# A change to a kernel

A Trainium2 kernel in raw Bass. Each change is traced through the code before it is run; then its result is given, and at the end why.

## The inputs

From the reference program:

~~~python
D_MODEL = 1024
BATCH = 1
SEQ = 512
DEPTH = 4
N_MIXERS = 3
SB_HEAD_DIM = 128
SB_HEADS = D_MODEL // SB_HEAD_DIM
DIFF_HALF_DIM = 128
DIFF_HEADS = D_MODEL // (2 * DIFF_HALF_DIM)
MEM_HEAD_DIM = 64
MEM_HEADS = 4
MEM_LEN = 256
MEM_WIDTH = MEM_HEADS * MEM_HEAD_DIM
MIX_WIDTH = D_MODEL
IN_WIDTH = 3 * MIX_WIDTH + MEM_WIDTH
OUT_IN_WIDTH = MIX_WIDTH + MEM_WIDTH
CONV_WIDTH = 3
D_FF = -(-8 * D_MODEL // (3 * 256)) * 256
BLOCK_Q = 128
N_DIFF = (DEPTH + 1) // 3
N_CONV = DEPTH // 3
NORM_EPS = 1e-6
HEAD_NORM_EPS = 1e-5
LAMBDA_STD = 0.1
DEPTH_2 = 1
D_A = D_MODEL
SGU_CHUNK = 128
SGU_GROUPS = 8
RWKV_HEAD = 64
D_B = D_MODEL
N_HEADS_B = D_B // RWKV_HEAD
LORA_W = _lora_dim(1.8, 0.5)
LORA_A = _lora_dim(1.8, 0.5)
LORA_G = _lora_dim(0.6, 0.8)
C_B = 3 * D_B + LORA_W + LORA_A + LORA_G
P_TOTAL = 2 * D_A + C_B + 2 * D_MODEL
D_FF_2 = 4 * D_MODEL
LN_EPS = 1e-5
GN_EPS = 64e-5
_first_inputs = second_inputs
_narrow_inputs = second_inputs
def setup_inputs(seed=0):
    out = dict(first_inputs(seed))
    for name, value in second_inputs(seed + 1).items():
        if name != "x":
            out[name + "_2"] = value
    return out
def setup_inputs(seed=0):
    import zlib
    import numpy as np
    out = dict(_drawn_inputs(seed))
    spreads = {}
    factors = {}
    for name, (base, spread) in spreads.items():
        noise = np.random.default_rng([zlib.crc32(name.encode()), seed]).standard_normal(out[name].shape)
        drawn = base * np.exp(spread * noise) if base else spread * noise
        out[name] = __import__('jax').numpy.asarray(drawn.astype(out[name].dtype))
    for name, factor in factors.items():
        out[name] = (out[name] * factor).astype(out[name].dtype)
    return out
~~~

## The kernel

This version passes the check below. Parts that the changes do not touch are left out, as marked.

~~~python
import math
from contextlib import ExitStack
import numpy as np
import concourse.bass as bass
from concourse import mybir
F32 = mybir.dt.float32
F32R = mybir.dt.float32r
ALU = mybir.AluOpType
ACT = mybir.ActivationFunctionType
AX = mybir.AxisListType
S = 512
D = 1024
KT = D // 128
DEPTH = 4
# ... lines 15 to 18 left out
C_RWKV = 2048
C_LORA = C_RWKV + 3072
C_GATE = 2048 + 3360
NSLOT = 2
HOP = 150.0
BUSY = "busy"
USZ = 2048
# ... lines 26 to 32 stand in the diff
    f = np.arange(128)[None, :]
    c[:, K_IDENT:K_IDENT + 128] = p == f
    c[:, K_ONES:K_ONES + 128] = 1.0
    c[:, K_MEAN:K_MEAN + 128] = 1.0 / D
    c[:, K_BONES:K_BONES + 128] = p // 64 == f // 64
    c[:, K_NTRI:K_NTRI + 128] = -(p >= f).astype(np.float32)
    c[:, K_NONE:K_NONE + 128] = -1.0
    s, t = p % 64, np.arange(64)[None, :]
# ... lines 41 to 47 stand in the diff
        c[:, K_LEV + 64 * n:K_LEV + 64 * n + 64] = (s // (2 * b) == t // (2 * b)) & (t // b == s // b + 1)
    c[:, K_EYE:K_EYE + 64] = s == t
    c[:, K_SCAN:K_SCAN + 512] = (np.arange(512) % 64 != 0)[None, :]
# ... lines 51 to 53 left out
def length(ap):
    return int(np.prod(ap.shape[1:]))
def latest(clock, toks):
    t = 0.0
    for x in toks:
        if isinstance(x, list):
            t = max(t, latest(clock, x))
# ... lines 61 to 69 stand in the diff
                continue
            if isinstance(t, list):
                self.wait(*t)
                continue
            key, val = t
            if self.seen.get(key, 0) < val:
                self.seen[key] = val
                self.prog.append(("wait", key, val))
    def put(self, fns, *toks):
# ... lines 79 to 85 stand in the diff
        self.n += 1
        tok = (self.name, self.n)
        if timed:
            self.put(fns, *toks)
            self.clock[tok] = self.t
# ... lines 91 to 97 stand in the diff
        return (self.name, self.n) if self.n else None
def mm(out, l, r, start, stop, skip=False):
    return (lambda e: e.matmul(out, l, r, start=start, stop=stop, skip_group_check=skip),
            length(out) * (0.417 if r.dtype == F32R else 1.667))
def tp(out, in_, ident):
    return lambda e: e.transpose(out, in_, ident), length(out) * 1.667
# ... lines 104 to 111 stand in the diff
    if op1 is None:
        return lambda e: e.tensor_scalar(out, a, s1, None, op0), 70 + 1.05 * length(out)
# ... lines 114 to 119 stand in the diff
    def __init__(self, nc, d, psum, at, plan):
        self.nc, self.d, self.P, self.plan = nc, d, psum, plan
        self.clock = {}
        self.pe, self.act, self.dve, self.pool, self.sp = [Queue(n, self.clock) for n in ("pe", "act", "dve", "pool", "sp")]
        self.units, self.used, self.nsplit, self.locked = [], 0, 0, False
        self.slot_free, self.fetched, self.ready, self.cnt = {}, {}, {}, {}
        self.bfree = [None] * 8
        self.gb, self.lb = [0, 1, 2, 3], 0
        self.m = at
    def run(self, *chains):
        live = [[0.0, n, g, False] for n, g in enumerate(chains)]
        while live:
            c = min(live, key=lambda x: x[:2])
            try:
                r = next(c[2])
            except StopIteration:
                live.remove(c)
                for x in live:
                    if x[3]:
                        x[0], x[3] = c[0], False
                continue
            c[3] = r is BUSY
            if r is BUSY:
                c[0] = max(c[0], min(x[0] for x in live if not x[3])) + 1.0
            else:
                c[0] = self.pe.t if r is None else latest(self.clock, [r])
    def dma(self, dst, src, key, *toks):
        self.sp.wait(*toks)
        self.cnt[key] = self.cnt.get(key, 0) + 16
        self.sp.prog.append(("do", lambda e: e.dma_start(dst, src), key, 16))
        return (key, self.cnt[key])
    def fetch(self, i):
        if i < len(self.plan):
            W, k0, kc, c0, w = self.plan[i]
            s, n = i % NSLOT, kc * w
            src = self.d[W[0]][W[1], k0 * 128:(k0 + kc) * 128, c0:c0 + w].rearrange("(k p) n -> p k n", p=128)
            self.fetched[i] = self.dma(self.m["raw"][s][:, 0:n].rearrange("p (k n) -> p k n", n=w), src, f"w{s}",
                                       self.ready.get(i - NSLOT))
    def presplit(self, i):
        if i < self.nsplit or i >= len(self.plan):
            return
        self.nsplit += 1
        s, n = i % NSLOT, self.plan[i][2] * self.plan[i][4]
        raw, hi, lo = self.m["raw"][s], self.m["hi"][s], self.m["lo"][s]
        t = self.fetched[i]
        th = self.act.op(act(hi[:, 0:n], raw[:, 0:n], ACT.Copy), t, self.slot_free.get(s), timed=False)
        tl = self.dve.op(tt(lo[:, 0:n], raw[:, 0:n], hi[:, 0:n].bitcast(F32), ALU.subtract), t, th, timed=False)
        self.ready[i] = [th, tl]
        self.fetch(i + NSLOT)
    def unit(self, W, k0, kc, c0, w):
# ... lines 170 to 179 stand in the diff
        return (self.m["hi"][s][:, 0:n].rearrange("p (k n) -> p k n", n=w),
                self.m["lo"][s][:, 0:n].rearrange("p (k n) -> p k n", n=w), self.ready.get(i), s)
    def bank(self, b):
        return self.P[:, b, :]
# ... lines 184 to 186 left out
    def gemm_t(self, parts, c0, ncols, post, width=256, banks=None, after=None):
        for cg in range(c0, c0 + ncols, width):
# ... lines 189 to 194 left out
            for pi, (W, k0, kc, H, L, a0, dep) in enumerate(parts):
                hi, lo, rdy, s = self.unit(W, k0, kc, cg, width)
                n = H.shape[-1]
                for mi, mo in enumerate(mts):
                    o = self.bank(bs[mi])[:, 0:n]
                    for k in range(kc):
                        first, last = pi == 0 and k == 0, pi == len(parts) - 1 and k == kc - 1
# ... lines 202 to 221 left out
    def gemm_n(self, W, c0, ncols, H, L, ntok, post, dep, after=None):
        for cg in range(c0, c0 + ncols, 256):
            while self.locked:
                yield BUSY
            self.locked = True
            hi, lo, rdy, s = self.unit(W, 0, KT, cg, 256)
            done = []
            for b2 in range(ntok // 2):
                b = self.lbank()
                for h in range(2):
                    t = 2 * b2 + h
                    o = self.bank(b)[:, 256 * h:256 * h + 256]
                    for k in range(KT):
                        ah, al = H[:, k, 128 * t:128 * t + 128], L[:, k, 128 * t:128 * t + 128]
                        g = [mm(o, ah, lo[:, k, :], k == 0, False), mm(o, al, hi[:, k, :], False, False),
                             mm(o, ah, hi[:, k, :], False, k == KT - 1)]
                        w = [rdy, dep[k], self.bfree[b]]
                        if k == KT - 1:
                            tok = self.pe.op(g, *w)
                        else:
                            self.pe.put(g, *w)
                        yield None
                done.append((b, tok))
            self.slot_free[s] = tok
            while after and not after():
                yield BUSY
            for b2, (b, tok) in enumerate(done):
                self.bfree[b] = post(b2, cg - c0, self.bank(b), tok)
            self.locked = False
    def barrier(self):
        toks = [q.last() for q in (self.pe, self.act, self.dve, self.pool)]
        for q in (self.pe, self.act, self.dve, self.pool):
# ... lines 254 to 262 stand in the diff
        o = self.bank(b)[:, 0:n]
        sqf = [None, None]
        for k in range(KT):
            sq = m["scr"][:, k % 2, 0:n]
            t = self.act.op(act(sq, x[:, k, :], ACT.Square), sqf[k % 2])
            sqf[k % 2] = self.pe.op(mm(o, m["c"][:, K_MEAN:K_MEAN + 128], sq, k == 0, k == KT - 1), t, self.bfree[b])
        rs = m["R"][:, 0:n]
        self.bfree[b], tr = self.rsqrt(rs, o, 1.0, 0, sqf[(KT - 1) % 2])
        toks, free = [], [None, None]
        for k in range(KT):
            g = m["v"][:, gc + k:gc + k + 1]
            dst = out(k)
            if isinstance(dst, tuple):
                y = m["scr"][:, 2 + k % 2, 0:n]
                t = self.dve.op(stt(y, x[:, k, :], g, rs, ALU.mult, ALU.mult), tr, free[k % 2])
                th = self.act.op(act(dst[0], y, ACT.Copy), t)
                free[k % 2] = self.dve.op(tt(dst[1], y, dst[0].bitcast(F32), ALU.subtract), th)
                toks.append(free[k % 2])
            else:
                toks.append(self.dve.op(stt(dst, x[:, k, :], g, rs, ALU.mult, ALU.mult), tr))
# ... lines 283 to 315 stand in the diff
        th = self.act.op(act(hi, src, ACT.Copy), *toks)
        return self.dve.op(tt(lo, src, hi.bitcast(F32), ALU.subtract), th, *toks)
    def load(self):
        m, d = self.m, self.d
        lds = []
        rows = m["rows"]
        z = self.pool.op(lambda e: e.memset(rows[:, :, :], 0.0))
# ... lines 323 to 333 stand in the diff
            put(0, 104 + j, d[n][0])
        put(0, 108, d["g_diff_head"][0])
        for j, n in enumerate(("g_mix_2", "w0_2", "a0_2", "k_k_2", "k_a_2", "r_k_2", "ln_x_w_2", "ln_x_b_2", "g_ffn_2")):
            put(1, 8 * j, d[n][0])
        put(1, 72, d["g_final_2"])
        for j in range(2):
# ... lines 340 to 350 stand in the diff
        self.bfree[0] = self.dve.op(cp(m["v"][:, :], self.P[:, 0, 0:384]), t)
        self.act.wait(self.bfree[0])
        for k in range(KT):
            b = 1 + k % 4
            g = [tp(self.P[:, b, 128 * i:128 * i + 128], m["xn"][:, i, 128 * k:128 * k + 128], ident) for i in range(4)]
            t = self.pe.op(g, tx, self.bfree[b])
            self.bfree[b] = t = self.act.op(act(m["x"][:, k, :], self.bank(b), ACT.Copy), t)
            self.norm_tile(k, 0, t)
        for k in range(KT):
# ... lines 360 to 363 left out
        for q in (self.pe, self.act, self.dve, self.pool):
            q.wait(tk)
        st, v = m["st"], m["v"]
# ... lines 367 to 374 left out
        self.barrier()
    def memory(self):
        m = self.m
        toks = self.rms(m["memT"], MEM, 88, lambda k: (m["memH"][:, k, :], m["memL"][:, k, :]))
        for i in range(DEPTH):
            W = ("w_mem_kv", i)
            kv = m["kvs"][:, i, :]
# ... lines 382 to 385 left out
            def vals(b2, c, o, tok, kv=kv, done=done):
                done.append(self.act.op(act(kv[:, 512:1024], o, ACT.Copy), tok))
                return done[-1]
# ... lines 389 to 391 left out
    def mem_attn(self, i, B):
        m, st, ident = self.m, self.m["st"], self.m["c"][:, K_IDENT:K_IDENT + 128]
# ... lines 394 to 399 left out
        for h in range(4):
# ... lines 401 to 410 left out
            te = self.act.op([act(p[:, q, :], sc[:, q, :], ACT.Exp, 0.125, nb[:, q:q + 1], l[:, q:q + 1]) for q in range(4)],
# ... lines 412 to 425 left out
            tv = self.pe.op([mm(o, vm[:, 256 * j + 64 * h:256 * j + 64 * h + 64], pT[:, j, :], j == 0, j == 1, True)
# ... lines 427 to 443 left out
    def attn_out(self, i, banks):
        m = self.m
        W = ("w_o", i)
# ... lines 447 to 449 left out
        T = {8: self.tmo[0], 9: self.tmo[1]}
# ... lines 451 to 454 left out
    def qkv(self, i):
        m = self.m
        W = ("w_in", i)
        part = [(W, 0, KT, m["aH"], m["aL"], 0, self.hn)]
        yield from self.mem_q(part)
        for g in range(4):
            while g >= 2 and g - 2 not in self.hdone:
                yield BUSY
            old = self.hdone.get(g - 2)
            done = []
            def to(name, scale):
                def post(mt, o, tok):
                    dst = m[name][:, 2 * (g % 2) + mt, :]
                    done.append(self.dve.op(stt(dst, o, scale, m["R"][:, :], ALU.mult, ALU.mult), tok, self.R, old))
                    return done[-1]
                return post
            def vals(b2, c, o, tok):
                t = self.act.op([act(m["vn"][:, g % 2, 2 * b2 + j, :], o[:, 256 * j:256 * j + 256], ACT.Copy,
                                     m["rc"][:, 2 * b2 + j:2 * b2 + j + 1]) for j in range(2)], tok, self.R, old)
                done.append(t)
                return t
            yield from self.gemm_t(part, 256 * g, 256, to("q", 128 ** -0.5))
            yield from self.gemm_t(part, D + 256 * g, 256, to("k", 1.0))
            yield from self.gemm_n(W, 2 * D + 256 * g, 256, m["aH"], m["aL"], 4, vals, self.hn)
            self.hready[g] = done
        yield from self.attn_out(i, None)
    def mix_guard(self, h):
        return self.tmo if h >= 4 else None
    def stick(self, u, B):
# ... lines 484 to 488 left out
        A = m["sA"][u]
# ... lines 490 to 546 left out
    def diff(self, u, B):
        m, st, c = self.m, self.m["st"], self.m["c"]
        ident = c[:, K_IDENT:K_IDENT + 128]
        ds, dT = m["ds"][u], m["dT"][u]
        tv = ty = tr = None
        while self.next < 4:
# ... lines 553 to 595 left out
            for f in range(2):
                o = self.bank(B + f)
                tv = self.pe.op([mm(o[:, 128 * j:512], m["vn"][:, par, j, 128 * f:128 * f + 128],
# ... lines 599 to 610 left out
            for f in range(2):
                y = ds[:, f, :]
                t1 = self.dve.op(stt(y, y, m["v"][:, 108 + f:109 + f], rs, ALU.mult, ALU.mult), t)
# ... lines 614 to 616 left out
    def conv(self, i):
        m = self.m
        W = ("w_in", i)
        part = [(W, 0, KT, m["aH"], m["aL"], 0, self.hn)]
        v, R = m["v"], m["R"][:, :]
        yield from self.mem_q(part)
        z = self.dve.op(lambda e: e.memset(m["cu"][:, :, 0:2], 0.0))
        free = [None] * 2
        tc = {}
        for mp in range(4):
            def gate_c(mt, o, tok):
                t = self.dve.op(tt(m["cc"][:, mt, :], o, R, ALU.mult), tok, free[mt])
                tc[mt] = self.pool.op((lambda e: e.tensor_tensor(m["cc"][:, mt, :], m["cc"][:, mt, :], R, ALU.mult), 1100.0), t)
# ... lines 630 to 660 left out
    def ffn(self, W1, W2, chunks, up0, post_gate, post_up, last):
        m = self.m
        part = [(W1, 0, KT, m["aH"], m["aL"], 0, self.hn)]
        self.tokh = {}
        end = sum(chunks[-1])
        c = 0
        for f0, n in chunks:
            while c < min(f0 + n + 2, end):
                if post_gate:
                    yield from self.gemm_t(part, 128 * c, 256, post_gate, after=self.known)
                yield from self.gemm_t(part, up0 + 128 * c, 256, lambda mt, o, tok, c=c: post_up(c, mt, o, tok),
                                       after=self.known)
# ... lines 673 to 684 left out
    def first(self):
# ... lines 686 to 689 left out
        sg, yy, R = m["scr"][:, 0:2, :], m["scr"][:, 2:4, :], m["R"][:, :]
        for i in range(DEPTH):
            kind = i % 3
            self.hcount = {}
            if kind == 2:
                self.mixed_tok, self.tmo, self.tmq = {}, [None, None], None
                self.run(self.norm(), self.conv(i), self.mem_attn(i, 5))
            else:
                self.gb = [0, 1]
                self.hready, self.hdone, self.next, self.mixed_tok, self.tmo, self.tmq = {}, {}, 0, {}, [None, None], None
                head = (self.stick, self.diff)[kind]
# ... lines 701 to 707 stand in the diff
                w = sg[:, mt, :]
                t = self.dve.op(tt(w, o, R, ALU.mult), tok, self.R, sgf[mt])
                ta = self.act.op(act(w, w, ACT.Silu), t)
                tg[mt] = self.pool.op((lambda e: e.tensor_tensor(w, w, R, ALU.mult), 1100.0), ta)
                return t
            def up(c, mt, o, tok):
                y = yy[:, mt, :]
                sgf[mt] = t = self.dve.op(tt(y, o, sg[:, mt, :], ALU.mult), tok, tg[mt], hf[mt])
                hf[mt] = self.tokh[c + mt] = self.split(y, m["bH"][:, (c + mt) % 16, :], m["bL"][:, (c + mt) % 16, :], t)
                return t
# ... lines 718 to 760 stand in the diff
        vec = lambda j: v[:, 128 + 8 * j + p:129 + 8 * j + p]
        P4 = self.P[:, 4 * u:4 * u + 4, :]
        bk = lambda j: P4[:, j, :]
        old, tok, lx, lw = list(end[u]), {}, m["lx"], A["lw"]
# ... lines 765 to 769 left out
        key = f"lora{u}"
        self.dma(lw[0:64, 0, :], d["w_lora_w_2"][0, :, sl], key, old)
        self.dma(lw[64:128, 0, :], d["a_lora_w_2"][0, :, sl], key)
        self.dma(lw[:, 1, :], d["g_lora_w_2"][0, 0:128, sl], key)
# ... lines 774 to 780 stand in the diff
        tw_ = self.pe.op(mm(bk(1), lw[0:64, 0, :], lx[0:64, 0, :], True, True), tw, tl, free(1))
        ta_ = self.pe.op(mm(bk(2), lw[64:128, 0, :], lx[64:128, 0, :], True, True), free(2))
        yield None
        t1 = self.act.op(act(A["lwd"], bk(1), ACT.Sigmoid, 1.0, vec(1)), tw_, old)
        free(1, t1)
        t2 = self.act.op(act(A["aa"], bk(2), ACT.Sigmoid, 1.0, vec(2)), ta_)
        free(2, t2)
        t1 = self.dve.op(ts(A["lwd"], A["lwd"], -math.exp(-0.5), None, ALU.mult), t1)
        tcs = self.dve.op((lambda e: e.tensor_tensor_scan(A["cs"], c[:, K_SCAN:K_SCAN + 512], A["lwd"], 0.0,
                                                          ALU.mult, ALU.add), 1200.0), t1)
        tg_ = self.pe.op([mm(bk(3), lw[:, 1, :], lx[:, 1, :], True, False),
                          mm(bk(3), lw[0:32, 2, :], lx[0:32, 2, :], False, True)], free(3))
        t3 = self.act.op(act(A["g"], bk(3), ACT.Copy), tg_)
        free(3, t3)
        yield None
        S0, S1, S2 = A["S0"], A["S1"], A["S2"]
        tk = self.dve.op(ts(A["kk"], A["k"], vec(3), None, ALU.mult), tok["k"])
        tq = self.act.op(act(S0, A["kk"], ACT.Square), tk)
        yield tq
        tq = t = self.pe.op(mm(bk(2), bones, S0, True, True), tq, free(2))
# ... lines 801 to 807 stand in the diff
        yield None
        tv = self.pe.op([tp(bk(3)[:, 128 * q:128 * q + 128], A["v"][:, 128 * q:128 * q + 128], ident) for q in range(4)],
                        tok["v"], free(3))
        yield from proj("r", 0, 0)
        nat = A["nat"]
        free(3, self.act.op(act(nat[:, 3, :], bk(3), ACT.Copy), tv))
        t = self.dve.op(stt(S2, A["r"], vec(5), A["k"], ALU.mult, ALU.mult), tk2, tok["r"])
        KR = A["KR"]
        ch = lambda x: x.rearrange("p (n t) -> p n t", t=64)
        t0 = self.dve.op(tt(S0, A["cs"], A["lwd"], ALU.subtract), tcs, tq, tk)
        yield t
        t = self.pe.op(mm(bk(2), bones, S2, True, True), t, free(2))
        te = self.act.op(act(S0, S0, ACT.Exp), t0)
# ... lines 821 to 833 left out
        for n, (src, t) in enumerate(((KR[:, 0, :], tK), (nb, tN), (kd, tX))):
# ... lines 835 to 867 left out
        for h in range(2):
            t0 = self.dve.op(tt(h8(q8(T))[:, h], q8(P4[:, h, 0:256]), low0, ALU.mult), t, tX)
# ... lines 870 to 885 left out
        at = lambda x: (lambda h, q: x[:, 256 * h + 64 * q:256 * h + 64 * q + 64])
# ... lines 887 to 891 left out
        for n in range(1, 6):
# ... lines 893 to 900 left out
            if n < 5:
                t2 = self.pe.op(blocks(2, at(Z), at(U)), tU, tZ, free(2))
# ... lines 903 to 959 left out
        O, Q = A["r"], A["k"]
        t = self.act.op(act(qef(O)[:, :, 0, :], qef(bk(2))[:, :, 0, :], ACT.Copy), to)
        free(2, t)
        t1 = self.dve.op(cp(qef(O)[:, :, 1, :], qef(bk(3))[:, :, 1, :]), to)
# ... lines 964 to 969 left out
        tq = self.act.op(act(Q, O, ACT.Square), t)
# ... lines 971 to 974 left out
        tr, t = self.rsqrt(Q, bk(1), 1.0 / 64, 2, t)
        free(1, tr)
        t = self.dve.op(stt(O, O, vec(6), Q, ALU.mult, ALU.mult), t)
        t = self.dve.op(stt(O, O, vec(7), A["v"], ALU.add, ALU.add), t)
# ... lines 979 to 993 stand in the diff
                    t = self.dve.op(tt(y, o, m["scr"][:, mt, :], ALU.mult), tok, tg[mt])
# ... lines 995 to 1069 stand in the diff
        rr, yy, R = m["scr"][:, 0:2, :], m["scr"][:, 2:4, :], m["R"][:, :]
        rf, hf = [None] * 2, [None] * 2
        def up(c, mt, o, tok):
            r, y = rr[:, mt, :], yy[:, mt, :]
            tr = self.dve.op(tt(r, o, R, ALU.mult), tok, self.R, rf[mt])
            rf[mt] = t = self.dve.op(stt(y, r, 0.0, r, ALU.max, ALU.mult), tr, hf[mt])
            hf[mt] = self.tokh[c + mt] = self.split(y, m["bH"][:, (c + mt) % 16, :], m["bL"][:, (c + mt) % 16, :], t)
            return tr
# ... lines 1078 to 1094 stand in the diff
        self.second()
def memory_map(nc):
    pos = [(int(nc.sbuf_base) + 63) // 64 * 64]
    m = {}
    def at(name, shape, dt=F32, off=None):
        n = 4 * int(np.prod(shape))
        o = pos[0] if off is None else off
        if off is None:
            pos[0] += (n + 63) // 64 * 64
        m[name] = nc.alloc_sbuf_tensor_at(name, [128] + list(shape), dt, offset=o)
        return o
# ... lines 1106 to 1110 left out
    for n in ("raw", "hi", "lo"):
        m[n] = [m[f"{n}{i}"] for i in range(NSLOT)]
    aH = at("aH", [10, S], F32R)
    aL = at("aL", [10, S], F32R)
    big = at("bH", [16, S], F32R)
    bL = at("bL", [16, S], F32R)
    at("c", [K_END])
# ... lines 1118 to 1128 stand in the diff
    at("memn", [2, D], off=big + 16384)
    at("memT", [KT, MEM], off=big + 24576)
    at("rows", [3, 128], off=big + 32768)
    at("memH", [KT, MEM], F32R, off=big + 40960)
    at("memL", [KT, MEM], F32R, off=big + 49152)
    at("kvs", [DEPTH, 1024], off=big)
    at("mixH", [8, S], F32R, off=big)
    at("mixL", [8, S], F32R, off=big + 16384)
    at("mp", [4, 256], off=big + 16384 + 8192)
    at("mpT", [2, S], off=big + 16384 + 12288)
    at("q", [4, S], off=big + 32768)
    at("k", [4, S], off=big + 40960)
    at("vn", [2, 4, 256], off=big + 49152)
    at("mq", [2, S], off=big + 57344)
    m["sA"] = [nc.alloc_sbuf_tensor_at(f"sA{u}", [128, 1280], F32, offset=ex + 5120 * u) for u in range(2)]
    at("ds0", [2, S], off=acc)
    at("dT0", [4, S], off=acc + 4096)
    at("ds1", [2, S], off=big + 61440)
    at("dT1", [4, S], off=ex)
    m["ds"], m["dT"] = [m["ds0"], m["ds1"]], [m["dT0"], m["dT1"]]
    at("cc", [2, S], off=big + 32768)
# ... lines 1150 to 1156 stand in the diff
        at(n, sh, off=r[0])
        r[0] += size
        r[1] -= size
        return m[n][:, :] if len(sh) == 1 else m[n]
    for u in range(2):
        place(f"LG{u}", [2, 2, 4, 128])
        place(f"nat{u}", [4, S])
    place("lx", [3, S])
    m["rw"] = []
    for u in range(2):
        rw = {n: m[f"{n}{u}"] for n in ("LG", "nat")}
# ... lines 1168 to 1182 left out
def second_order_program(nc, d):
    m = memory_map(nc)
    with ExitStack() as ctx:
        psum = ctx.enter_context(nc.psum_tensor("P", [128, 8, 512], F32))
        first = Program(nc, d, psum, m, None)
        first.build()
        prog = Program(nc, d, psum, m, first.units)
# ... lines 1190 to 1193 left out
        def run(eng, q):
            for what, *a in q.prog:
                if what == "wait":
                    eng.wait_ge(sem[a[0]], a[1])
                else:
                    ins = a[0](eng)
                    if a[1]:
                        ins.then_inc(sem[a[1]], a[2])
        @block.sync
        def _(e):
            run(e, prog.sp)
        @block.tensor
        def _(e):
            run(e, prog.pe)
        @block.scalar
        def _(e):
            run(e, prog.act)
        @block.vector
        def _(e):
            run(e, prog.dve)
        @block.gpsimd
        def _(e):
# ... lines 1216 to 1220 left out
def kernel(**inputs):
# ... lines 1222 to 1232 left out
    d["spill"] = nc.dram_tensor("spill_dram", (128, KT * S), F32, kind="Internal").ap()
    d["kv"] = nc.dram_tensor("kv_dram", (DEPTH, 128, 1024), F32, kind="Internal").ap()
# ... lines 1235 to 1238 left out
~~~

## The check

Each version is built for the chip and then run in the instruction-level simulator with its race detector on. The run must end, and the outputs must be finite and agree with the reference within bounds. A version can fail by a data race, a semaphore race, a deadlock, NaN or inf, wrong values, a read of memory that it has not written, or a refusal by the build. The simulator fills memory that was never written with NaN and refuses most reads of bytes that still belong to an earlier tile.

## Change 1, to the kernel above

~~~diff
--- before.py
+++ after.py
@@ -26,7 +26,7 @@
 EXPSET = "natural_log_exp_and_others"
 K_IDENT, K_ONES, K_MEAN, K_BONES, K_NTRI, K_NONE, K_LH, K_LOW, K_LEV, K_EYE, K_SCAN, K_DIST, K_UP, K_EPS = (
     0, 128, 256, 384, 512, 640, 768, 896, 960, 1344, 1408, 1920, 2432, 2560)
-K_END = 2564
+K_END = 2565
 def constants():
     c = np.zeros((128, K_END), np.float32)
     p = np.arange(128)[:, None]
@@ -41,7 +41,7 @@
     c[:, K_LH:K_LH + 64] = t > s
     c[:, K_LH + 64:K_LH + 128] = t >= s
     c[:, K_LOW:K_LOW + 64] = (s % 2 == 1) & (t == s - 1)
-    c[:, K_EPS:K_EPS + 4] = [1e-6, 1e-5, 64e-5, 0.0]
+    c[:, K_EPS:K_EPS + 5] = [1e-6, 1e-5, 64e-5, 0.0, 10.0 * math.log(2.0)]
     c[:, K_UP:K_UP + 128] = p <= f
     for n in range(6):
         b = 1 << n
@@ -61,9 +61,10 @@
         elif x is not None:
             t = max(t, clock.get(x, 0.0))
     return t
+TABLES = {ACT.Exp: EXPSET, ACT.Ln: EXPSET, ACT.Sigmoid: "sigmoid", ACT.Tanh: "sigmoid", ACT.Silu: "silu", ACT.Gelu: "gelu"}
 class Queue:
     def __init__(self, name, clock):
-        self.name, self.n, self.prog, self.seen, self.t, self.clock = name, 0, [], {}, 0.0, clock
+        self.name, self.n, self.prog, self.seen, self.t, self.clock, self.table = name, 0, [], {}, 0.0, clock, None
     def wait(self, *toks):
         for t in toks:
             if t is None:
@@ -79,7 +80,15 @@
         self.wait(*toks)
         self.t = max(self.t, latest(self.clock, toks) + HOP) + sum(f[1] for f in fns)
         for f in fns:
-            self.prog.append(("do", f[0], None, 0))
+            self.emit(f)
+    def emit(self, f):
+        table = TABLES.get(f[2]) if len(f) > 2 else None
+        if table and table != self.table:
+            self.table = table
+            self.t += 1300.0
+            if table == EXPSET:
+                self.prog.append(("do", lambda e: e.preload_act_table_set(EXPSET), None, 0))
+        self.prog.append(("do", f[0], None, 0))
     def op(self, fns, *toks, timed=True):
         fns = fns if isinstance(fns, list) else [fns]
         fns = [f if isinstance(f, tuple) else (f, 500.0) for f in fns]
@@ -91,7 +100,7 @@
         else:
             self.wait(*toks)
             for f in fns:
-                self.prog.append(("do", f[0], None, 0))
+                self.emit(f)
         self.prog[-1] = ("do", fns[-1][0], self.name, 1)
         return tok
     def last(self):
@@ -104,8 +113,8 @@
 def act(out, in_, func, scale=1.0, bias=0.0, accum=None):
     ns = 200 + 0.8 * length(out)
     if func == ACT.Copy:
-        return lambda e: e.activation(out, in_, func, scale=scale), ns
-    return lambda e: e.activation(out, in_, func, bias=bias, scale=scale, accum_out=accum), ns
+        return lambda e: e.activation(out, in_, func, scale=scale), ns, func
+    return lambda e: e.activation(out, in_, func, bias=bias, scale=scale, accum_out=accum), ns, func
 def tt(out, a, b, op):
     return lambda e: e.tensor_tensor(out, a, b, op), 70 + 1.05 * length(out)
 def ts(out, a, s1, s2, op0, op1=None):
@@ -114,6 +123,8 @@
     return lambda e: e.tensor_scalar(out, a, s1, s2, op0, op1), 70 + 1.05 * length(out)
 def stt(out, a, s, b, op0, op1):
     return lambda e: e.scalar_tensor_tensor(out=out, in0=a, scalar=s, in1=b, op0=op0, op1=op1), 70 + 1.05 * length(out)
+def recip(x, y):
+    return lambda e: e.reciprocal(x, y), 70 + 6.3 * length(x)
 def cp(out, in_):
     return lambda e: e.tensor_copy(out, in_), 70 + 1.05 * length(out)
 class Program:
@@ -170,10 +181,9 @@
         i = self.used
         self.used += 1
         self.units.append((W, k0, kc, c0, w))
+        self.act.t += 200 + 0.8 * kc * w
+        self.dve.t += 70 + 1.05 * kc * w
         if self.plan:
-            if i == 0:
-                for j in range(NSLOT):
-                    self.fetch(j)
             self.presplit(i)
             self.presplit(i + 1)
         s, n = i % NSLOT, kc * w
@@ -254,9 +264,9 @@
             q.wait([t for t in toks if t and t[0] != q.name])
             if q.n:
                 q.wait(q.last())
-    def rsqrt(self, dst, src, scale, eps, *toks):
-        t = self.act.op(act(dst, src, ACT.Sqrt, scale, self.m["c"][:, K_EPS + eps:K_EPS + eps + 1]), *toks)
-        return t, self.dve.op(lambda e: e.reciprocal(dst, dst), t)
+    def rsqrt(self, dst, src, scale, eps, *toks, bias=0.0):
+        t = self.act.op(act(dst, src, ACT.Ln, scale, self.m["c"][:, K_EPS + eps:K_EPS + eps + 1]), *toks)
+        return t, self.act.op(act(dst, dst, ACT.Exp, -0.5, bias), t)
     def rms(self, x, n, gc, out):
         m = self.m
         b = 4
@@ -283,33 +293,30 @@
         return toks
     def norm_tile(self, k, gc, tok):
         m = self.m
-        x, acc, sq = m["x"][:, k, :], m["acc"][:, :], m["sq"][:, :]
+        x, acc = m["x"][:, k, :], m["acc"][:, :]
         if k == 0:
-            self.hn, self.R = [None] * KT, None
-            self.ss = self.pool.op((lambda e: e.tensor_tensor(acc, x, x, ALU.mult), 1100.0), tok)
+            self.hn, self.R, self.sqf = [None] * KT, None, [None, None]
+            self.ss = self.act.op(act(acc, x, ACT.Square), tok)
         else:
-            t = self.pool.op((lambda e: e.tensor_tensor(sq, x, x, ALU.mult), 1100.0), tok, self.ss)
-            self.ss = self.pool.op((lambda e: e.tensor_tensor(acc, acc, sq, ALU.add), 1100.0), t)
+            sq = (m["sq"][:, :], m["scr"][:, 3, :])[k % 2]
+            t = self.act.op(act(sq, x, ACT.Square), tok, self.sqf[k % 2])
+            self.ss = self.sqf[k % 2] = self.pool.op((lambda e: e.tensor_tensor(acc, acc, sq, ALU.add), 1100.0), t, self.ss)
         if gc is not None:
             g = m["v"][:, gc + k:gc + k + 1]
             hi, lo = m["aH"][:, k, :], m["aL"][:, k, :]
             t = self.act.op(act(hi, x, ACT.Copy, g), tok)
             self.hn[k] = self.dve.op(stt(lo, x, g, hi.bitcast(F32), ALU.mult, ALU.subtract), t)
-    def norm(self, expset=False):
+    def norm(self):
         m, c = self.m, self.m["c"]
         acc, R, rc = m["acc"], m["R"][:, :], m["rc"][:, :]
+        yield self.ss
         t = self.pe.op([mm(self.bank(7), c[:, K_MEAN:K_MEAN + 128], acc[:, :], True, True)] +
                        [mm(self.P[:, 6, q:q + 1], acc[:, 128 * q:128 * q + 128], c[:, K_MEAN:K_MEAN + 1], True, True)
                         for q in range(4)], self.ss, self.bfree[6], self.bfree[7])
-        eps = c[:, K_EPS:K_EPS + 1]
-        t1 = self.act.op(act(R, self.bank(7), ACT.Sqrt, 1.0, eps), t)
-        t2 = self.act.op(act(rc, self.P[:, 6, 0:4], ACT.Sqrt, 1.0, eps), t)
-        self.bfree[7], self.bfree[6] = t1, t2
-        if expset:
-            self.act.put([(lambda e: e.preload_act_table_set(EXPSET), 1300.0)])
-        t = self.dve.op(lambda e: e.reciprocal(R, R), t1)
-        self.R = [t, self.dve.op(lambda e: e.reciprocal(rc, rc), t2)]
-        yield t
+        self.bfree[7], t1 = self.rsqrt(R, self.bank(7), 1.0, 0, t)
+        self.bfree[6], t2 = self.rsqrt(rc, self.P[:, 6, 0:4], 1.0, 0, t)
+        self.R = [t1, t2]
+        yield t1
     def known(self):
         return self.R is not None
     def split(self, src, hi, lo, *toks):
@@ -323,11 +330,9 @@
         def put(t, r, src, n=128):
             k = src.shape[0] // n
             lds.append((rows[r:r + k, t, 0:n], src.rearrange("(r p) -> r p", p=n)))
-        for i in range(DEPTH):
-            put(0, 8 * i, d["g_mix"][i])
-            put(0, 32 + 8 * i, d["g_ffn"][i])
-        for j in range(3):
-            put(0, 64 + 8 * j, d["conv_w"][0, j])
+        put(0, 0, d["g_mix"].rearrange("a n -> (a n)"))
+        put(0, 32, d["g_ffn"].rearrange("a n -> (a n)"))
+        put(0, 64, d["conv_w"].rearrange("a j n -> (a j n)"))
         put(0, 88, d["g_mem"])
         put(0, 96, d["g_final"])
         for j, n in enumerate(("lam_q1", "lam_k1", "lam_q2", "lam_k2")):
@@ -340,11 +345,16 @@
             put(2, 32 * j, d["shift_b_2"][0, j, 0:26 * 128])
             put(2, 32 * j + 26, d["shift_b_2"][0, j, 26 * 128:3360], 32)
         tc = self.dma(m["c"][:, 0:128], d["const"][:, 0:128], "ldi")
-        tx = self.dma(m["xn"][:, :, :], d["x"][0].rearrange("(t p) d -> p t d", p=128), "ldx")
+        xs = d["x"][0].rearrange("(t p) d -> p t d", p=128)
+        tx = [self.dma(m["xn"][:, q, :], xs[:, q, :], f"ldx{q}") for q in range(4)]
         for dst, src in lds:
             t = self.dma(dst, src, "ld", z)
+        if self.plan:
+            self.fetch(0)
         tm = self.dma(m["memn"][:, :, :], d["mem"][0].rearrange("(t p) d -> p t d", p=128), "ldm")
         tk = self.dma(m["c"][:, 128:K_END], d["const"][:, 128:K_END], "ldc")
+        if self.plan:
+            self.fetch(1)
         ident = m["c"][:, K_IDENT:K_IDENT + 128]
         g = [tp(self.P[:, 0, 128 * i:128 * i + 128], rows[:, i, :], ident) for i in range(3)]
         t = self.pe.op(g, tc, t)
@@ -701,7 +711,7 @@
                 def second_chain():
                     yield from self.mem_attn(i, 5)
                     yield from head(1, 5)
-                self.run(self.norm(kind == 0), self.qkv(i), head(0, 2), second_chain())
+                self.run(self.norm(), self.qkv(i), head(0, 2), second_chain())
                 self.gb = [0, 1, 2, 3]
             sgf, hf, tg = [None] * 2, [None] * 2, [None] * 2
             def gate(mt, o, tok):
@@ -718,43 +728,54 @@
             last = self.norm_post(8 * (i + 1) if i + 1 < DEPTH else None)
             self.run(self.norm(), self.ffn(("w_ffn_in", i), ("w_ffn_out", i), [(0, 12), (12, 10)], FF, gate, up, last))
         self.run(self.norm())
-        self.xdone = [self.dve.op(stt(m["x"][:, k, :], m["x"][:, k, :], m["v"][:, 96 + k:97 + k], R, ALU.mult, ALU.mult), self.R)
-                      for k in range(KT)]
-        self.barrier()
-    def rwkv(self, dep):
-        m, d = self.m, self.d
+        self.xdone = []
+        RR, R = self.R, m["R"][:, :]
+        for k in range(KT):
+            x = m["x"][:, k, :]
+            t = self.dve.op(stt(x, x, m["v"][:, 96 + k:97 + k], R, ALU.mult, ALU.mult), RR)
+            self.norm_tile(k, 128, t)
+            self.xdone.append(t)
+    def rwkv(self):
+        m, d, dep = self.m, self.d, self.hn
         part = [(("w_in_2", 0), 0, KT, m["aH"], m["aL"], 0, dep)]
         self.spilled = self.dma(d["spill"].rearrange("p (k n) -> p k n", n=S), m["x"][:, :, :], "spill", self.xdone)
         tl = [None] * 3
         def lora(mt, o, tok):
             n = 32 if mt == 2 else 128
             out = m["lx"][0:n, mt, :]
-            ta, t = self.shift(o, tok, 24 + mt, out, n)
+            ta, t = self.shift(o, tok, 24 + mt, out, m["rw"][mt % 2][("S1", "S1", "S2")[mt]][0:n], n)
             if mt == 0:
                 t = self.act.op(act(out[0:64], out[0:64], ACT.Tanh), t)
             else:
                 t = self.act.op(act(out, out, ACT.Sigmoid), t)
             tl[mt] = t
             return ta
-        self.run(self.gemm_t(part, C_LORA, 256, lora))
-        self.run(self.gemm_t(part, C_LORA + 256, 128, lambda mt, o, tok: lora(2, o, tok), 128))
-        self.barrier()
+        def loras():
+            yield from self.gemm_t(part, C_LORA, 256, lora, after=self.known)
+            yield from self.gemm_t(part, C_LORA + 256, 128, lambda mt, o, tok: lora(2, o, tok), 128)
+        self.run(self.norm(), loras())
         self.otok = {}
         end = [[], []]
         def chain(u):
             for p in range(u, 8, 2):
                 yield from self.pair(p, u, part, tl, end)
         self.run(chain(0), chain(1))
-        toks = []
+        for q in (self.act, self.dve, self.pool):
+            q.wait(end)
+        self.end = end
+    def branch(self):
+        m = self.m
+        self.bd = []
         for p in range(8):
-            toks.append(self.split(m["o"][:, p, :], m["bH"][:, p, :], m["bL"][:, p, :], self.otok[p], end))
-        self.xback = self.dma(m["x"][:, :, :], d["spill"].rearrange("p (k n) -> p k n", n=S), "spill", toks)
-        return toks
-    def shift(self, o, tok, tile, out, n=128, toks=None):
+            self.bd.append(self.split(m["o"][:, p, :], m["bH"][:, p, :], m["bL"][:, p, :], self.otok[p]))
+            yield self.bd[-1]
+        self.xback = self.dma(m["x"][:, :, :], self.d["spill"].rearrange("p (k n) -> p k n", n=S), "spill", self.bd)
+    def shift(self, o, tok, tile, out, tmp, n=128, toks=None):
         v = self.m["v"]
-        ta = self.act.op(act(out, o[0:n], ACT.Copy, v[0:n, 256 + tile:257 + tile]), tok, toks)
-        t = self.dve.op(stt(out[:, 1:512], o[0:n, 0:511], v[0:n, 288 + tile:289 + tile], out[:, 1:512], ALU.mult, ALU.add), ta)
-        return t, t
+        t0 = self.dve.op(tt(tmp, o[0:n], self.m["R"][0:n, :], ALU.mult), tok, self.R, toks)
+        ta = self.act.op(act(out, tmp, ACT.Copy, v[0:n, 256 + tile:257 + tile]), t0)
+        t = self.dve.op(stt(out[:, 1:512], tmp[:, 0:511], v[0:n, 288 + tile:289 + tile], out[:, 1:512], ALU.mult, ALU.add), ta)
+        return t0, t
     def pair(self, p, u, part, tl, end):
         m, c, A, v, d = self.m, self.m["c"], self.m["rw"][u], self.m["v"], self.d
         ident, bones = c[:, K_IDENT:K_IDENT + 128], c[:, K_BONES:K_BONES + 128]
@@ -774,7 +795,7 @@
         tw = self.dma(lw[0:32, 2, :], d["g_lora_w_2"][0, 128:160, sl], key)
         def proj(name, j, b):
             def post(mt, o, t):
-                ta, tok[name] = self.shift(o, t, 8 * j + p, A[name], 128, old)
+                ta, tok[name] = self.shift(o, t, 8 * j + p, A[name], A["S1" if j == 1 else "S2"], 128, old)
                 return ta
             return self.gemm_t(part, C_RWKV + 1024 * j + 128 * p, 128, post, 128, [4 * u + b])
         yield from proj("k", 1, 0)
@@ -801,7 +822,7 @@
         yield from proj("v", 2, 1)
         t = self.dve.op(ts(S1, bk(2), 1e-24, None, ALU.max), t)
         free(2, t)
-        _, t = self.rsqrt(S1, S1, 1.0, 3, t)
+        _, t = self.rsqrt(S1, S1, 2.0 ** 20, 3, t, bias=c[:, K_EPS + 4:K_EPS + 5])
         tk = self.dve.op(tt(A["kk"], A["kk"], S1, ALU.mult), t)
         t = self.dve.op(ts(S1, A["aa"], 1.0, vec(4), ALU.subtract, ALU.mult), t2, tk)
         tk2 = self.dve.op(stt(A["k"], S1, 1.0, A["k"], ALU.add, ALU.mult), t)
@@ -979,15 +1000,17 @@
         self.otok[p] = t = self.dve.op(tt(m["o"][:, p, :], O, A["g"], ALU.mult), t, self.spilled)
         end[u] = [tp_, tr, t]
         yield t
-    def gated(self, Wp, gc, dep, first, bdep):
+    def gated(self, Wp, gc, first, bdep):
         m = self.m
-        gpart = [(("w_in_2", 0), 0, KT, m["aH"], m["aL"], 0, dep)]
+        gpart = [(("w_in_2", 0), 0, KT, m["aH"], m["aL"], 0, self.hn)]
         ppart = [((Wp, 0), 0, KT, m["bH"], m["bL"], 0, bdep)]
-        free, tg = [None] * 2, [None] * 2
+        free, tg = self.g01, [None] * 2
         for mp in range(4):
             def gate(mt, o, tok):
-                tg[mt] = self.act.op(act(m["scr"][:, mt, :], o, ACT.Sigmoid), tok, free[mt])
-                return tg[mt]
+                w = m["scr"][:, mt, :]
+                t = self.dve.op(tt(w, o, m["R"][:, :], ALU.mult), tok, self.R, free[mt])
+                tg[mt] = self.act.op(act(w, w, ACT.Sigmoid), t)
+                return t
             def mix(mt, o, tok, mp=mp):
                 y = m["mixed"][:, 2 * mp + mt, :]
                 if first:
@@ -995,75 +1018,84 @@
                     free[mt] = t
                 else:
                     w = m["scr"][:, 2 + mt, :]
-                    t = self.dve.op(tt(w, o, m["scr"][:, mt, :], ALU.mult), tok, tg[mt])
+                    t = self.dve.op(tt(w, o, m["scr"][:, mt, :], ALU.mult), tok, tg[mt], self.g23[mt])
                     free[mt] = self.dve.op(tt(y, y, w, ALU.add), t)
                 return t
-            self.run(self.gemm_t(gpart, gc + 256 * mp, 256, gate))
-            self.run(self.gemm_t(ppart, 256 * mp, 256, mix))
-    def sgu(self, dep):
+            yield from self.gemm_t(gpart, gc + 256 * mp, 256, gate)
+            yield from self.gemm_t(ppart, 256 * mp, 256, mix)
+    def sgu_values(self):
         m, c, d = self.m, self.m["c"], self.d
         W = ("w_in_2", 0)
-        part = [(W, 0, KT, m["aH"], m["aL"], 0, dep)]
         ident = c[:, K_IDENT:K_IDENT + 128]
-        bar = [q.last() for q in (self.pe, self.act, self.dve, self.pool)]
-        self.dma(m["lnw"][:, :], d["sgu_ln_w_2"][0:1, :].to_broadcast([128, D]), "sgu", bar)
+        self.dma(m["lnw"][:, :], d["sgu_ln_w_2"][0:1, :].to_broadcast([128, D]), "sgu", self.end)
         self.dma(m["lnb"][:, :], d["sgu_ln_b_2"][0:1, :].to_broadcast([128, D]), "sgu")
         self.dma(m["wsn"][:, :, :], d["sgu_w_2"][0].rearrange("g i j -> i g j"), "sgu")
-        tl = self.dma(m["sb"][0:1, :], d["sgu_b_2"].rearrange("a g i -> a (g i)"), "sgu")
+        self.tl = self.dma(m["sb"][0:1, :], d["sgu_b_2"].rearrange("a g i -> a (g i)"), "sgu")
+        self.tv = [None] * 4
+        def vals(b2, cc, o, tok):
+            for j in range(2):
+                q = 2 * b2 + j
+                self.tv[q] = self.act.op(act(m["vg"][:, q, cc:cc + 256], o[:, 256 * j:256 * j + 256], ACT.Gelu,
+                                             m["rc"][:, q:q + 1]), tok, self.R)
+            return self.tv[2 * b2 + 1]
+        yield from self.gemm_n(W, D, D, m["aH"], m["aL"], 4, vals, self.hn)
         up = c[:, K_UP:K_UP + 128].unsqueeze(1).to_broadcast([128, 4, 128])
         for b in range(2):
             t = self.pe.op([tp(self.P[:, 4 + b, 128 * i:128 * i + 128], m["wsn"][:, 4 * b + i, :], ident) for i in range(4)],
-                           tl, self.bfree[4 + b])
-            tws = self.dve.op(tt(m["wsT"][:, 4 * b:4 * b + 4, :], self.bank(4 + b).rearrange("p (g i) -> p g i", g=4), up, ALU.mult), t)
-            self.bfree[4 + b] = tws
-        def vals(b2, cc, o, tok):
-            dst = m["vg"][:, 2 * b2:2 * b2 + 2, cc:cc + 256]
-            self.tv = self.act.op(act(dst, o.rearrange("p (t n) -> p t n", t=2), ACT.Gelu), tok)
-            return self.tv
-        self.run(self.gemm_n(W, D, D, m["aH"], m["aL"], 4, vals, dep))
-        st = m["st"]
-        toks = []
+                           self.tl, self.bfree[4 + b])
+            self.tws = self.dve.op(tt(m["wsT"][:, 4 * b:4 * b + 4, :], self.bank(4 + b).rearrange("p (g i) -> p g i", g=4), up,
+                                      ALU.mult), t)
+            self.bfree[4 + b] = self.tws
+    def sgu_norm(self):
+        m, st = self.m, self.m["st"]
+        self.tln = []
         for q in range(4):
             y = m["vg"][:, q, :]
             bs = m["bs"][:, q, :]
             t = self.dve.op([lambda e, y=y, bs=bs, j=j: e.bn_stats(bs[:, 6 * j:6 * j + 6], y[:, 512 * j:512 * j + 512])
-                             for j in range(2)], self.tv, tl)
+                             for j in range(2)], self.tv[q], self.tl)
             ag = st[:, 8 + 4 * q:10 + 4 * q]
             t = self.dve.op(lambda e, ag=ag, bs=bs: e.bn_aggr(ag, bs), t)
             rs = st[:, 10 + 4 * q:11 + 4 * q]
+            yield t
             _, t = self.rsqrt(rs, ag[:, 1:2], 1.0, 1, t)
+            yield t
             t = self.dve.op(ts(y, y, ag[:, 0:1], rs, ALU.subtract, ALU.mult), t)
+            yield t
             t = self.dve.op(tt(y, y, m["lnw"][:, :], ALU.mult), t)
-            toks.append(self.dve.op(tt(y, y, m["lnb"][:, :], ALU.add), t))
-        uf, sf, bt = [None] * 2, [None] * 2, {}
+            yield t
+            self.tln.append(self.dve.op(tt(y, y, m["lnb"][:, :], ALU.add), t))
+            yield self.tln[-1]
+    def sgu_gate(self):
+        m, c = self.m, self.m["c"]
+        part = [(("w_in_2", 0), 0, KT, m["aH"], m["aL"], 0, self.hn)]
+        uf, sf, self.ad = self.g01, self.g23, {}
         ones1 = c[0:1, K_ONES:K_ONES + 128]
         def gate_u(mt, o, tok):
             g = mt
             u = g % 2
             us, ss = m["scr"][:, u, :], m["scr"][:, 2 + u, :]
-            ta = self.act.op(act(us, o, ACT.Gelu), tok, uf[u])
+            t0 = self.dve.op(tt(us, o, m["R"][:, :], ALU.mult), tok, self.R, uf[u])
+            ta = self.act.op(act(us, us, ACT.Gelu), t0)
             b = 4 + u
             ops = [mm(self.bank(b), ones1, m["sb"][0:1, 128 * g:128 * g + 128].unsqueeze(1).to_broadcast([1, 4, 128]), True, False)]
             for q in range(4):
                 ops.append(mm(self.P[:, b, 128 * q:128 * q + 128], m["vg"][:, q, 128 * g:128 * g + 128], m["wsT"][:, g, :],
                               False, q == 3))
-            t = self.pe.op(ops, toks, tws, self.bfree[b])
+            t = self.pe.op(ops, self.tln, self.tws, self.bfree[b])
             t = self.dve.op(tt(ss, self.bank(b), us, ALU.mult), t, ta, sf[u])
             self.bfree[b] = uf[u] = t
-            sf[u] = bt[g] = self.split(ss, m["bH"][:, g, :], m["bL"][:, g, :], t)
-            return ta
-        self.run(self.gemm_t(part, 0, D, gate_u))
-        return [bt[g] for g in range(8)]
+            sf[u] = self.ad[g] = self.split(ss, m["bH"][:, g, :], m["bL"][:, g, :], t)
+            return t0
+        yield from self.gemm_t(part, 0, D, gate_u)
     def second(self):
         m = self.m
-        dep = self.rms(m["x"], S, 128, lambda k: (m["aH"][:, k, :], m["aL"][:, k, :]))
-        self.barrier()
-        bd = self.rwkv(dep)
-        self.gated("w_proj_b_2", C_GATE + D, dep, True, bd)
-        self.barrier()
-        bd = self.sgu(dep)
-        self.gated("w_proj_a_2", C_GATE, dep, False, bd)
-        self.barrier()
+        self.rwkv()
+        self.g01, self.g23 = [None] * 2, [None] * 2
+        self.run(self.sgu_values(), self.branch())
+        self.run(self.gated("w_proj_b_2", C_GATE + D, True, self.bd), self.sgu_norm())
+        self.run(self.sgu_gate())
+        self.run(self.gated("w_proj_a_2", C_GATE, False, self.ad))
         t = [self.split(m["mixed"][:, k, :], m["bH"][:, k, :], m["bL"][:, k, :]) for k in range(KT)]
         self.dve.wait(self.xback)
         self.run(self.gemm_t([(("w_out_2", 0), 0, KT, m["bH"], m["bL"], 0, t)], 0, D, self.norm_post(128 + 64)))
@@ -1078,17 +1110,18 @@
         self.run(self.norm(), self.ffn(("w_ffn1_2", 0), ("w_ffn2_2", 0), [(0, 12), (12, 10), (22, 10)], 0, None, up,
                                        self.norm_post(None)))
         self.run(self.norm())
-        toks = [self.dve.op(stt(m["x"][:, k, :], m["x"][:, k, :], m["v"][:, 200 + k:201 + k], R, ALU.mult, ALU.mult), self.R)
-                for k in range(KT)]
         ident = m["c"][:, K_IDENT:K_IDENT + 128]
         o = self.d["out"][0].rearrange("(t p) d -> p t d", p=128)
-        for t4 in range(4):
-            for h in range(2):
-                b = 2 * (t4 % 2) + h
-                g = [tp(self.P[:, b, 128 * k:128 * k + 128], m["x"][:, 4 * h + k, 128 * t4:128 * t4 + 128], ident) for k in range(4)]
-                t = self.pe.op(g, toks, self.bfree[b])
-                self.bfree[b] = te = self.act.op(act(m["y"][:, t4, 512 * h:512 * h + 512], self.bank(b), ACT.Copy), t)
-            t = self.dma(o[:, t4, :], m["y"][:, t4, :], "out", te)
+        for k in range(KT):
+            x = m["x"][:, k, :]
+            t = self.dve.op(stt(x, x, m["v"][:, 200 + k:201 + k], R, ALU.mult, ALU.mult), self.R)
+            b = k % 4
+            g = [tp(self.P[:, b, 128 * q:128 * q + 128], x[:, 128 * q:128 * q + 128], ident) for q in range(4)]
+            t = self.pe.op(g, t, self.bfree[b])
+            self.bfree[b] = te = self.act.op(act(m["y"][:, :, 128 * k:128 * k + 128],
+                                                 self.bank(b).rearrange("p (q n) -> p q n", q=4), ACT.Copy), t)
+            if k % 2:
+                t = self.dma(o[:, :, 128 * k - 128:128 * k + 128], m["y"][:, :, 128 * k - 128:128 * k + 128], "out", te)
         self.sp.wait(t)
     def build(self):
         self.first()
@@ -1118,11 +1151,11 @@
     at("v", [384])
     at("st", [48])
     kv = at("kv", [2, 512])
-    scr = at("R", [S])
+    at("R", [S])
+    at("rc", [4])
     acc = at("acc", [S])
     at("sq", [S])
     at("scr", [4, S])
-    at("rc", [4])
     ex = pos[0]
     exn = int(nc.sbuf_usable_end) // 64 * 64 - ex
     at("xn", [4, D], off=big)
@@ -1150,7 +1183,7 @@
     at("cu", [2, S + 8], off=big + 32768 + 4096)
     at("cy", [2, S], off=big + 32768 + 8320)
     at("o", [KT, S], off=m0)
-    regions = [[big, 65536], [scr, 14336], [kv, 4096], [aH + 16384, 4096], [aL + 16384, 4096], [ex, exn]]
+    regions = [[big, 65536], [acc, 12288], [kv, 4096], [aH + 16384, 4096], [aL + 16384, 4096], [ex, exn]]
     def place(n, sh):
         size = (4 * int(np.prod(sh)) + 63) // 64 * 64
         r = next(r for r in regions if r[1] >= size)
~~~

### Trace

Step 1. The diff, hunk by hunk.
- Constants: one more column, K_END 2565, holding 10·ln 2 at K_EPS+4.
- Queue: `emit` adds table preloads. `act` returns a third field. A new `recip` has no printed user.
- `unit`: timing only. The first two fetches move into `load`.
- `rsqrt`: becomes Ln then Exp, both on ACT.
- `norm_tile`: squares on ACT, alternating `sq` and `scr[3]`. `norm`: yields `self.ss` first, banks 6 and 7.
- `load`: fewer row DMAs, x in four DMAs with their own keys.
- End of `first`: calls `norm_tile(k, 128, t)`, so the second block uses R. `rwkv`: its norm runs beside the lora gemm, barriers go.
- `shift`: new `tmp` (S1/S2), R applied there. `pair`: scaled rsqrt.
- `gated`, `sgu_*`: generators, chained by `g01`, `g23`, `bd`, `ad`.
- `second`: the four `self.barrier()` lines are removed.
- Output: transposed per k. Memory map: `rc` moves, the scratch region starts at `acc`.

Step 2. Constants. 2564·4 = 10256 and 2565·4 = 10260 bytes both round to 10304, so nothing after `c` moves. The row list has 5 entries for `K_EPS:K_EPS + 5`, and 2560+5 = 2565. In bounds.

Step 3. Does the scaled rsqrt give the same value? exp(-0.5·ln(2^20·x) + 10·ln 2) = x^-0.5 · 2^-10 · 2^10. Yes. With x at least 1e-24 the Ln argument is about 1e-18, so it is finite. In `pair`, `tr` is now the Ln token; it is the reader of bank 1, so `free(1, tr)` is right, and the DVE op waits on the Exp token.

Step 4. `emit` and the semaphore. `self.prog[-1] = ("do", fns[-1][0], self.name, 1)` replaces the last entry. The preload is appended before the real instruction, so the increment stays on the real one.

Step 5. `norm_tile`. k=0: ACT writes acc. k=1: ACT writes scr[3], Pool adds after `t, self.ss`. k=2: ACT writes sq with `sqf[0]` None. k=3: scr[3] again, waiting on the Pool token of k=1. k=7 waits on k=5. Could the k=1 write hit an earlier reader of scr[3]? In the end-of-`first` call, `t` is a DVE token issued after every split's lo, which waited for its hi. That closes it for the splits' reads. The tokens that `norm_post` passes are in left-out lines.

Step 6. `norm` yields before R exists. `ffn` and `loras` pass `after=self.known`. `qkv` and `conv` start with `mem_q`, whose body is left out; whether it waits for R is not shown.

Step 7. End of `first`. `RR` is saved because `norm_tile` at k=0 clears `self.R`. The new Ln into R waits on PE, which waits on the Pool sum, which waits on the last ACT square, which waits on the last DVE `stt` that read the old R. Ordered.

Step 8. `shift`. The bank is released by `t0`, its only reader. `tmp` is read by ACT, then by the DVE `stt` that waits on `ta`, so a later DVE write into the same `tmp` comes after the ACT read. For r and v, both in S2, the DVE chain repeats this. The first `lw` DMA waits on an empty `old`. Earlier on SP, the fetch issued from the second lora unit waits on an ACT token emitted after the norm's Exp, because the posts of the first unit wait for `known`. Ordered.

Step 9. Space. The region shrinks from 14336 to 12288 bytes, R having left. Most `place` calls are left out, so the total cannot be formed.

Step 10. rwkv to branch to first gate. ACT, DVE and Pool wait on `end`, and SP waits on `self.end` before the `lnw` DMA. The split of o[p] waits on `otok[p]`. `gated` waits on `bd` as its dep. Then `sgu_gate` rewrites bH[g], which PE read in `gated`: the ACT copy waits on `t`, a DVE token behind a PE token of `ops`, emitted after every matmul of the previous run. The skill's TensorE page says MATMULs start and complete in program order, so the reads are over. No fault at this handover.

Step 11. Gated a to the final split. The line is `t = [self.split(m["mixed"][:, k, :], m["bH"][:, k, :], m["bL"][:, k, :]) for k in range(KT)]`. No token is passed. In `split`, `th = self.act.op(act(hi, src, ACT.Copy), *toks)` therefore waits on nothing. The old code had `self.barrier()` directly before it, making ACT wait for the last PE and DVE tokens; that line is a removed one. Does ACT hold some other late wait?

The last trip is mp = 3. The gate posts put ACT Sigmoid on the queue, waiting on a DVE token for the gate product. Then `unit` for the ppart calls `presplit(i)` and `presplit(i + 1)`; the latter's ACT copy waits on `slot_free` of the other slot, which is at most the gate unit's last matmul. The ppart matmuls, 8 k tiles for two outputs, read bH[0..7] and bL[0..7]. The mix posts are DVE only: `tt(w, ...)` and `tt(y, y, w, ALU.add)` into mixed[6] and mixed[7]. Nothing emitted after them makes ACT wait on that PE token or those DVE tokens.

So ACT copies mixed[0] into bH[0] while PE may still be reading bH[0] for ppart mp=3, and reads mixed[6] and mixed[7] with no order after the DVE adds that write them.

Step 12. Could another wait cover it? `self.dve.wait(self.xback)` is on DVE, comes after, and concerns x. The lo op runs on DVE after its own adds but waits only on `th`. The skill's overview says the engines are independent and meet only through semaphores, so no order exists between ACT here and PE or DVE.

Step 13. The tail. In the output loop each transpose waits on its own `stt`, and the y DMA for odd k waits on an ACT token behind the even one. No fault is seen there.

Step 14. Weighing. The missing order at the final split is in the program on every schedule: bH[0] write-after-read between ACT and PE, and mixed[6..7] read-after-write between DVE and ACT. A race detector should report it before any value is compared. The unseen parts, `mem_q` and the placements, could only bring an earlier fault. The forecast is a data race.

Verdict before the run: it fails with a data race (chance of passing: 5 in 100).

### Result

The version failed with a data race.

~~~text
RaceCondition: Single-core race (core 0)
WRITE(bH_58) without proper synchronization with prior op READ(bH_58) which is PE instruction #17001, but this WRITE is only synchronized with PE instructions through #16998.
Prior Instruction I-19549 :  PE Matmult out=[dt.float32@P_set+1024:[[4096, 128], [1, 512]]] in=[dt.float32r@bH_58_set:[[8192, 128], [1, 512]], dt.float32r@hi1_54_set:[[2048, 128], [1, 128]]] start_tensor_calc=False stop_tensor_calc=False tile_size=(128, 128) tile_position=(0, 0) 
Current Instruction I-24593 : ACT Activation out=[dt.float32r@bH_58_set:[[8192, 128], [1, 512]]] in=[dt.float32@mixed_133_set:[[4096, 128], [1, 512]], 0, 1, 0] func=ActivationFunctionType.Copy  update:S[s_act]++1
~~~

## Trying a fix

Step 11 found it: the message's ACT Copy is the final split's `mixed[0]` into `bH[0]`. PE #17001 reads `bH[0]` into bank 2, likely for the mp = 3 `ppart`; #16998 likely ends the preceding gate unit. ACT needs the last PE and DVE tokens.

~~~diff
--- before.py
+++ after.py
@@ -1097,5 +1097,6 @@
         self.run(self.sgu_gate())
         self.run(self.gated("w_proj_a_2", C_GATE, False, self.ad))
-        t = [self.split(m["mixed"][:, k, :], m["bH"][:, k, :], m["bL"][:, k, :]) for k in range(KT)]
+        done = [self.pe.last(), self.dve.last()]
+        t = [self.split(m["mixed"][:, k, :], m["bH"][:, k, :], m["bL"][:, k, :], done) for k in range(KT)]
         self.dve.wait(self.xback)
         self.run(self.gemm_t([(("w_out_2", 0), 0, KT, m["bH"], m["bL"], 0, t)], 0, D, self.norm_post(128 + 64)))
~~~

`done` is taken once, after the second `gated` has been emitted, so every split waits for the last reads of `bH` and `bL` and the last adds into `mixed`. Neither token depends on the split, so no cycle forms, and no space is added. The risk is a later fault that this one hid: `norm_post`, the last `ffn`, the output loop or the values. The printed handovers there look ordered, but some lines are left out. Chance of passing: 83 in 100.

The patched version passed the check.

The pass bears out step 11's write pair. It does not show alone that `self.dve.last()` is needed: the failing run did not report the `mixed` pair, and no chip ran the patched version. Tying the reader to mp = 3 guesses at left-out `gemm_t` lines, marked likely. That ACT needs both tokens is said too strongly: in the printed `mix` the last add follows a product that waits for its PE token, so `self.dve.last()` alone would likely order both pairs, though the `gemm_t` lines that hand over that token are left out.

The patch cures the fault. It gives up overlap of the earlier copies with the last adds into `mixed`; tokens kept per tile at `tt(y, y, w, ALU.add)`, together with `self.pe.last()`, would avoid that. The per-tile tokens alone would not do, since the mp = 3 matmuls still read `bH[0]` after `mixed[0]` is complete.

## Why change 1 failed

The rule comes from the overview page of the Trainium skill: engines run in parallel and meet only through semaphores, and unsynced access to the same memory is a real hazard. Before the change, the `self.barrier()` after the last `gated` run protected both `bH`/`bL` and `mixed`. A chip could overwrite `bH` under a running matmul; the kernel was not run there.

The trace in hindsight. The forecast was right, and step 11 decided it. Its second pair, `mixed[6]` and `mixed[7]`, is real in the printed lines but was not reported; the patched version orders it through `self.dve.last()` in `done`.

Step 1 is false in "the four `self.barrier()` lines are removed": the diff removes three from `second`; others go from `first` and `rwkv`.

Steps 5, 6 and 9 left doubts on unprinted lines (the tokens of `norm_post`, `mem_q`, the placements). The patched version passed with those parts unchanged, which settles them for the simulator only.

To carry over. When a barrier is removed from a kernel with hand-placed waits, check that each access after it is still ordered, by its own token or through earlier waits, behind the accesses before it that it conflicts with: a read behind the last writes of its bytes, a write behind their last reads and writes; here a helper called with no tokens had relied wholly on the barrier.
